# A change to a kernel

A Trainium2 kernel in raw Bass. Each change is traced through the code before it is run; then its result is given, and at the end why.

## The inputs

From the reference program:

~~~python
D_MODEL = 2048
BATCH = 1
SEQ = 256
DEPTH = 2
D_MIX = D_MODEL
HEAD_DIM = 128
N_HEADS_A = 8
N_HEADS_B = 8
D_A = N_HEADS_A * HEAD_DIM
D_B = N_HEADS_B * HEAD_DIM
IDX_HEADS = 16
IDX_DIM = 64
TOPK_MAX = 256
Q_BLOCK = 128
RET_CHUNK = 128
N_BUCKETS = 32
MAX_EXACT = 16
MAX_DISTANCE = 128
ROPE_BASE = 10000.0
EPS = 1e-6
IN_SIZES = (D_A, HEAD_DIM, HEAD_DIM, D_A, IDX_HEADS * IDX_DIM, IDX_DIM, IDX_HEADS, D_B, D_B, D_B, D_B)
N_IN = 2 * D_A + 2 * HEAD_DIM + IDX_HEADS * IDX_DIM + IDX_DIM + IDX_HEADS + 4 * D_B
DEPTH_2 = 1
PLE_DIM = 256
D_CONV = D_MODEL // 2
CONV_K = 3
D_REC = D_MODEL // 2
HG_HEAD_DIM = 128
HG_HEADS = D_REC // HG_HEAD_DIM
HG_VDIM = D_REC // HG_HEADS
CHUNK = 64
LB_FLOOR = 1e-30
IN_SPLITS = [D_CONV, D_CONV, D_CONV, D_CONV,
             D_REC, D_REC, D_REC, D_REC,
             D_MODEL, D_MODEL]
IN_COLS = sum(IN_SPLITS)
_drawn_inputs = setup_inputs
def setup_inputs(seed=0):
    out = dict(first_inputs(seed))
    for name, value in second_inputs(seed + 1).items():
        if name != "x":
            out[name + "_2"] = value
    return out
def setup_inputs(seed=0):
    import zlib
    import numpy as np
    out = dict(_drawn_inputs(seed))
    spreads = {}
    factors = {'q_norm_gain': 8.0,
     'k_norm_gain': 8.0,
     'ret_norm_gain': 4.968,
     'norm_mix_g_2': 4.236,
     'hg_norm_g_2': 64.0,
     'ple_norm_g_2': 64.0,
     'final_norm_g_2': 7.743,
     'p_2': 8.0,
     'w_ple_gate_2': 8.0,
     'w_ple_proj_2': 8.0}
    for name, (base, spread) in spreads.items():
        noise = np.random.default_rng([zlib.crc32(name.encode()), seed]).standard_normal(out[name].shape)
        drawn = base * np.exp(spread * noise) if base else spread * noise
        out[name] = __import__('jax').numpy.asarray(drawn.astype(out[name].dtype))
    for name, factor in factors.items():
        out[name] = (out[name] * factor).astype(out[name].dtype)
    return out
~~~

## The kernel

This version passes the check below. Parts that the changes do not touch are left out, as marked.

~~~python
from contextlib import ExitStack, contextmanager
import math
import numpy as np
import concourse.bass as bass
from concourse import mybir
F32 = mybir.dt.float32
F32R = mybir.dt.float32r
I32 = mybir.dt.int32
U8 = mybir.dt.uint8
ALU = mybir.AluOpType
ACT = mybir.ActivationFunctionType
AX = mybir.AxisListType.X
ds = bass.ds
P = 128
D = 2048
S = 256
M = S // P
KT = D // P
DEPTH = 2
HD = 128
NH = 8
DA = NH * HD
IH, ID = 16, 64
TOPK = min(256, S // 4)
NB = 32
# ... lines 26 to 28 left out
CH = 512
# ... lines 30 to 35 left out
WI = KI + ID
QB = WI + IH
KB = QB + DA
VB = KB + DA
GB = VB + DA
N_IN = GB + DA
NCH = N_IN // CH
TAIL = N_IN - NCH * CH
IN2 = 6 * D
C_ID = 0
C_MASK = C_ID + P
C_INV = C_MASK + 2 * P
C_QG = C_INV + HD // 2
C_KG = C_QG + M * NH
C_B = C_KG + M * NH
# ... lines 51 to 53 left out
C_N = C_PW + 2
V1 = {"b_mod": (0, 96), "norm_gain": (96, 32)}
# ... lines 56 to 59 left out
    _at += _k
# ... lines 61 to 66 stand in the diff
    k[:, C_ID:C_ID + P] = np.eye(P)
# ... lines 68 to 88 left out
class Seen:
    def __init__(self, eng, sem, start=0):
        self.eng, self.sem, self.n, self.i, self.per, self.base = eng, sem, start, None, 0, 0
    def wait(self, more=1):
        self.n += more
        self.eng.wait_ge(self.sem, self.n + self.base if self.i is None else self.i * self.per + (self.base + self.n))
# ... lines 95 to 101 stand in the diff
        for s, n in per.items():
            s.i, s.per, s.base, s.n = i, n, s.n, 0
        yield i
        for s, n in per.items():
            assert s.n == n, (s.sem, s.n, n)
            s.i, s.n, s.base = None, s.base + turns * n, 0
def bc(ap, n):
    return ap.unsqueeze(len(ap.shape)).broadcast_to([*ap.shape, n])
def build(nc, x, c, positions, rel_bias, norm_gain, w_mod, b_mod, w_in, q_norm_gain, k_norm_gain, ret_norm_gain,
# ... lines 111 to 113 left out
    with ctx:
        def sb(name, shape, dt=F32):
            return ctx.enter_context(nc.sbuf_tensor(name, shape, dt))
        def sem(name):
            return ctx.enter_context(nc.semaphore(name))
        xres = sb("xres", [P, M, D])
        ht_hi = sb("ht_hi", [P, KT, S], F32R)
        ht_lo = sb("ht_lo", [P, KT, S], F32R)
        proj = sb("proj", [P, M, 8192])
        raw = sb("raw", [P, RAW, 4, CH])
        w_hi = sb("w_hi", [P, SPL, 2, CH], F32R)
        w_lo = sb("w_lo", [P, SPL, 2, CH], F32R)
        scr = sb("scr", [P, 6144])
        kst = sb("kst", [P, C_N])
        lvm = sb("lvm", [P, 5, P], U8)
        vcol = sb("vcol", [P, P + NV2])
        modc = sb("modc", [P, DEPTH * 48])
        acol = sb("acol", [P, DEPTH * KT])
# ... lines 132 to 139 left out
        mv = proj[:, 0, N_IN + 296:N_IN + 304].rearrange("p (n k) -> p n k", n=4)
        ident = kst[:, C_ID:C_ID + P]
        maskt = kst[:, C_MASK:C_MASK + 2 * P]
# ... lines 143 to 161 stand in the diff
            return vcol[:, P + V2[n][0] + i:P + V2[n][0] + i + k]
        bias = scr[:, 0:3072].rearrange("p (h k) -> p h k", h=NH)
        lb_s = scr[:, 3072:3840].rearrange("p (b k) -> p b k", b=2)
# ... lines 165 to 167 left out
        ttmp = scr[:, 5888:6144]
# ... lines 169 to 195 left out
        tps = ctx.enter_context(nc.psum_tensor("tps", [P, 2, CH], F32))
        sps = ctx.enter_context(nc.psum_tensor("sps", [P, 2, CH], F32))
        gates = nc.dram_tensor("gates", (DEPTH * KT, P), F32, kind="Internal").ap()
        s_const = sem("s_const")
        s_x = sem("s_x")
        s_vec = sem("s_vec")
        s_pos = sem("s_pos")
        s_rb = sem("s_rb")
# ... lines 204 to 206 left out
        raw_landed = [sem(f"raw_landed{j}") for j in range(RAW)]
        hi_ready = sem("hi_ready")
        raw_read = sem("raw_read")
# ... lines 210 to 213 left out
        act_link = sem("act_link")
# ... lines 215 to 227 stand in the diff
        rstd_ready = sem("rstd_ready")
# ... lines 229 to 234 left out
        k_ready = sem("k_ready")
# ... lines 236 to 303 left out
        x_rows = x[0].rearrange("(m p) d -> p m d", p=P)
# ... lines 305 to 307 left out
        wm = [ktiles(w_mod[l]) for l in range(DEPTH)]
        wi = [ktiles(w_in[l]) for l in range(DEPTH)]
        wo = [ktiles(w_out[l]) for l in range(DEPTH)]
# ... lines 311 to 313 left out
        def full(w):
            return lambda j, col, n: w[:, 4 * j:4 * j + 4, ds(col, n)]
        def two(j, col, n):
            return (wa2 if j < 2 else wb2)[:, 4 * (j % 2):4 * (j % 2) + 4, ds(col, n)]
        REC, GATES, CONV = 4096, 8192, 0
# ... lines 319 to 321 left out
        def _(sp):
            free = Seen(sp, raw_read)
            sp.dma_start(vcol[0:96, 0:P], b_mod.rearrange("l (k p) -> (l k) p", p=P)).then_inc(s_vec, 16)
            sp.dma_start(vcol[96:128, 0:P], norm_gain.rearrange("l (k p) -> (l k) p", p=P)).then_inc(s_vec, 16)
            for name, ap in (("c", c), ("norm_mix_g_2", norm_mix_g_2), ("hg_norm_g_2", hg_norm_g_2),
# ... lines 327 to 330 left out
                sp.dma_start(xn[o:o + k, 0, 0, :], ap.rearrange("l (k p) -> (l k) p", p=P)).then_inc(s_vec, 16)
# ... lines 332 to 357 stand in the diff
            with loop(sp, 4, {free: 8}) as i:
                pieces(two, i * CH, CH)
            with loop(sp, 4, {free: 8}) as i:
# ... lines 361 to 363 left out
            for j in range(RAW):
                free.wait(2)
                sp.dma_start(raw[:, j, 0:2, :], wp2[:, :, j * CH:(j + 1) * CH]).then_inc(raw_landed[j], 16)
            sp.wait_ge(fin_ready, 2)
            sp.dma_start(out_rows, proj[:, :, 0:D]).then_inc(s_out, 16)
            sp.wait_ge(s_out, 16)
        @block.tensor
        def _(pe):
            pe.sem_inc(split_used, SPL)
            pe.sem_inc(turned, 2)
            pe.sem_inc(mod_summed, 2)
            pe.sem_inc(qi_turned, 2)
            pe.sem_inc(qn_turned, 2)
# ... lines 377 to 386 stand in the diff
                        if x % group == 0:
                            taken.wait()
                        lo.wait()
                        for u, kt in enumerate(kts):
                            for m in range(M):
                                hi_m, lo_m = (a[:, kt, m * P:(m + 1) * P] for a in (ht_hi, ht_lo))
                                start, stop = x % group == 0 and u == 0, x % group == group - 1 and u == len(kts) - 1
                                o = acc[:, buf, m, 0:width]
                                pe.matmul(o, hi_m, w_hi[:, slot, u, 0:width], start=start, stop=False)
# ... lines 396 to 405 stand in the diff
                        body(i + 1, False)
                elif turns == 1:
                    body(0, True)
# ... lines 409 to 414 stand in the diff
                with loop(pe, n, {t_in: 2, t_lo: 2}):
                    for b in range(2):
                        t_in.wait()
                        t_lo.wait()
                        for m in range(M):
                            tr = pe.transpose(tps[:, b, m * P:(m + 1) * P], xn[:, b, m, :], ident)
                        tr.then_inc(turned, 1)
            pe.wait_ge(s_vec, 16 * 11)
# ... lines 423 to 450 stand in the diff
                for m in range(M):
                    pe.transpose(tps[:, 0, m * P:(m + 1) * P], xn[:, 0, m, :], ident)
                    tr = pe.transpose(tps[:, 0, S + m * P:S + (m + 1) * P], xn[:, 1, m, :], ident)
                tr.then_inc(k_turned, 1)
            def index_scores():
                ktt.wait()
                with loop(pe, 4, {qin: 2, qit: 1, dots: 4}):
                    for b in range(2):
                        qin.wait()
                        for m in range(M):
                            tr = pe.transpose(tps[:, 0, b * S + m * P:b * S + (m + 1) * P], xn[:, b, m, :], ident)
                        tr.then_inc(qi_turned, 1)
# ... lines 463 to 470 left out
            def sparse_heads():
                with loop(pe, 4, {qn: 2, qtr: 2, prb: 2, ptr: 2, yr: 2}):
                    for b in range(2):
                        qn.wait()
                        for m in range(M):
                            tr = pe.transpose(tps[:, b, m * P:(m + 1) * P], xn[:, b, m, :], ident)
# ... lines 477 to 495 left out
            def retention():
                with loop(pe, 4, {rd: 2, rq: 2, rs: 2, rt: 2}) as i:
                    for b in range(2):
                        rd.wait()
                        for w in range(2):
                            for m in range(M):
                                tr = pe.transpose(tps[:, b, w * S + m * P:w * S + (m + 1) * P], rqk[:, b, w, m, :], ident)
                        tr.then_inc(rqk_turned, 1)
# ... lines 504 to 515 left out
                                  stop=True).then_inc(ret_out, 1)
# ... lines 517 to 524 stand in the diff
                retention()
# ... lines 526 to 532 stand in the diff
                hx2.wait()
# ... lines 534 to 571 left out
            def conv():
                with loop(pe, 4, {cin: 2, cy: 2}):
                    for b in range(2):
                        cin.wait()
                        cy.wait()
                        for m in range(M):
                            pe.transpose(tps[:, b, m * P:(m + 1) * P], xn[:, b, m, :], ident)
                            tr = pe.transpose(tps[:, b, S + m * P:S + (m + 1) * P], lgc[:, b, m, :], ident)
# ... lines 580 to 583 left out
            for col, n in W2_PARTS:
                if col == GATES:
                    gemm(n // 2, chunk_halves(2), 8, side=hgrn,
                         side_per={s: 2 for s in (hin, hx1, hx2, hat_r, haxr, hyr)})
# ... lines 588 to 605 left out
            t_lo.rest(2)
            gemm(1, [(j, (0, 1)) for j in range(4)], 1)
# ... lines 608 to 621 stand in the diff
            def link(ins):
# ... lines 623 to 657 stand in the diff
                        t_out.wait()
# ... lines 659 to 667 left out
            def row_sums(n_x):
# ... lines 669 to 671 left out
                linked.wait(2)
                act.activation(st[:, 2:4], st[:, 0:2], ACT.Sqrt, bias=eps, scale=1.0 / D).then_inc(root_ready, 1)
            act.wait_ge(vec_turned, 1)
            link(act.activation(vcol[:, :], tps[:, 0, 0:P + NV2], ACT.Copy))
            act.activation(v2("c", 0, KT), v2("c", 0, KT), ACT.Silu).then_inc(vec_ready, 1)
            act.wait_ge(rot_ready, 1)
            act.activation(cs[:, 1, :, :], ang, ACT.Sin).then_inc(rot_done, 1)
# ... lines 679 to 713 stand in the diff
                act.activation(proj[:, :, GB:GB + DA], proj[:, :, GB:GB + DA], ACT.Silu).then_inc(ga_ready, 1)
                rr.wait()
                act.activation(st[:, 24:42], st[:, 4:22], ACT.Sqrt, bias=eps, scale=1.0 / HD).then_inc(root_ready, 1)
                ktn.wait()
                act.activation(kit, tps[:, 0, 0:S], ACT.Copy)
                act.activation(ktile, tps[:, 0, S:2 * S], ACT.Copy, scale=v2("k_norm_gain", l)).then_inc(kt_ready, 1)
                with loop(act, 4, {qtn: 2, dr: 4}):
                    qtn.wait(2)
                    act.activation(qt, tps[:, 0, :].rearrange("p (b t) -> p b t", b=2), ACT.Copy).then_inc(qit_ready, 1)
# ... lines 723 to 726 left out
                with loop(act, 4, {qnt: 2, mx: 2, pbt: 2}):
# ... lines 728 to 737 left out
                    for b in range(2):
                        pbt.wait()
                        act.activation(pt[:, b, :], tps[:, b, 0:384], ACT.Copy).then_inc(pt_ready, 1)
                with loop(act, 4, {rqt_t: 2, rout: 2, rvar: 1}) as i:
# ... lines 742 to 745 left out
                    for b in range(2):
                        rout.wait()
                        for m in range(M):
                            r = act.activation(ro[:, b, m, :], sps[:, b, m * P:(m + 1) * P], ACT.Copy,
                                               scale=kst[:, ds(C_QG + m * NH + 2 * i + b, 1)])
                        r.then_inc(ret_taken, 1)
                    rvar.wait()
# ... lines 753 to 758 stand in the diff
            xr.wait(4)
            row_sums(2)
            turn(KT // 2, scale=v2("norm_mix_g_2", 0, KT))
            hgt, hgf, hgd1, hgd2, hga, hgo = (Seen(act, s) for s in (hg_turned, hg_f, hg_d1, hg_d2, hg_a, hg_o))
            hgt.skip(1)
            def hgrn_cross():
                hga.wait()
                act.activation(hax, tps[:, 0, 0:P], ACT.Copy).then_inc(hg_axr, 1)
            def hgrn_squares():
                hgo.wait()
                for m in range(M):
                    act.activation(hy[:, m, :], tps[:, 1, S + m * P:S + (m + 1) * P], ACT.Square,
                                   scale=HD ** -0.5, accum_out=st[:, m:m + 1]).then_inc(hg_ss, 1)
# ... lines 772 to 833 left out
            for m in range(M):
                act.activation(proj[:, m, 0:D], xres[:, m, :], ACT.Square, accum_out=st[:, m:m + 1]).then_inc(act_link, 1)
            linked.wait(2)
            act.activation(st[:, 2:4], st[:, 0:2], ACT.Sqrt, bias=eps, scale=1.0 / D).then_inc(root_ready, 1)
# ... lines 838 to 843 stand in the diff
            dve.sem_inc(logits_ready, 2)
            dve.sem_inc(yb_ready, 2)
            dve.sem_inc(hg_y, 1)
            dve.sem_inc(cv_y, 2)
            dve.sem_inc(cv_lo, 2)
            linked = Seen(dve, dve_link)
            def link(ins):
                ins.then_inc(dve_link, 1)
                linked.wait()
# ... lines 853 to 859 stand in the diff
                    evac(g, b)
# ... lines 861 to 871 stand in the diff
                        if side:
                            side(t, x, first)
                body(0, True)
                if turns > 1:
# ... lines 876 to 887 stand in the diff
                if bias is not None:
                    per.update({linked: 2, t_lo: 2})
                else:
                    t_lo.skip(2 * n)
                with loop(dve, n, per) as i:
                    for b in range(2):
                        t_hi.wait()
                        at = ds(kt0 + 2 * i + b, 1)
# ... lines 896 to 906 left out
                            r = dve.tensor_tensor(o, tps[:, b, 0:S], h, ALU.subtract)
# ... lines 908 to 914 stand in the diff
                r = dve.tensor_scalar(ang[:, m, :], kst[:, C_INV:C_INV + HD // 2], pcol[:, m:m + 1], None, ALU.mult)
# ... lines 916 to 927 left out
            dve.tensor_tensor(ang_n, ang, ang_n, ALU.min).then_inc(rot_ready, 1)
            for m in range(M):
                o = slice(0, P) if m == 0 else slice(P, 384)
                r = dve.tensor_scalar(rel[:, o], prow[:, 0:(m + 1) * P], pcol[:, m:m + 1], -1.0, ALU.subtract, ALU.mult)
            link(r)
            link(dve.tensor_scalar(bucket, rel, 0.0, float(EXACT), ALU.max, ALU.min))
# ... lines 934 to 942 stand in the diff
            dve.wait_ge(lb_exp, 1)
            link(dve.reciprocal(lb_t[:, 0, :], lb_t[:, 1, :]))
            link(dve.tensor_tensor(lb_t[:, 0, :], lb_t[:, 0, :], lb_t[:, 1, :], ALU.mult))
            link(dve.tensor_tensor(lb_t[:, 1, :], lb_t[:, 0, :], lb_t[:, 0, :], ALU.subtract))
# ... lines 947 to 979 stand in the diff
            gar, xfree, mbr = Seen(dve, ga_ready), Seen(dve, x_ready), Seen(dve, idx_causal)
            mbd = Seen(dve, mb_ready)
# ... lines 982 to 991 stand in the diff
                for m in range(M):
                    link(dve.tensor_tensor(sq, proj[:, m, 0:DA + HD], proj[:, m, 0:DA + HD], ALU.mult))
                    r = dve.tensor_reduce(st[:, 4 + 9 * m:13 + 9 * m], sq.rearrange("p (h d) -> p h d", d=HD), AX, ALU.add)
# ... lines 995 to 1072 left out
                def gated(g, b):
                    xfree.wait()
                    dve.tensor_tensor(proj[:, 1, b * 1024:(b + 1) * 1024].rearrange("p (m n) -> p m n", m=M),
                                      acc[:, b, :, :],
# ... lines 1077 to 1083 stand in the diff
            hsg, hln, hwr, har, hrt = (Seen(dve, s) for s in (hg_sig, hg_ln, hg_w, hg_a, hg_rstd))
            bsc = hb.rearrange("p (m t) -> p m t", m=M)
            lfs = hs[:, 0:S].rearrange("p (m t) -> p m t", m=M)
            def hgrn_merge():
                har.wait()
                for r in range(5):
                    dve.sem_inc(dve_passed, 1)
                    src = (sps[:, r // 2, r % 2 * S:(r % 2 + 1) * S] if r < 4 else tps[:, 1, 0:S])\
# ... lines 1092 to 1165 left out
            def merge(g, b):
                gt = proj[:, :, ds(4096 + b * 2048 + (g - b) * (CH // 2), CH)]
# ... lines 1168 to 1170 left out
            def add_x(g, b):
                xs = xres[:, :, ds(g * CH, CH)]
                dve.tensor_tensor(xs, acc[:, b, :, :], xs, ALU.add).then_inc(acc_taken, 1)
# ... lines 1174 to 1182 left out
            dve.tensor_tensor(xres[:, :, :], xres[:, :, :], proj[:, :, 0:D], ALU.add).then_inc(x_ready, 1)
# ... lines 1184 to 1186 left out
            for m in range(M):
                dve.scalar_tensor_tensor(proj[:, m, 0:D], xres[:, m, :], st[:, 22 + m:23 + m], proj[:, 0, 4096:6144],
                                         ALU.mult, ALU.mult).then_inc(fin_ready, 1)
# ... lines 1190 to 1209 stand in the diff
            idr, slr, yr, ybr = Seen(pool, idx_ready), Seen(pool, sel_ready), Seen(pool, y_ready, 2), Seen(pool, yb_ready, 2)
# ... lines 1211 to 1222 left out
            def causal(t, fill, done):
                for m in range(M):
                    o = t[:, 0:P] if m == 0 else t[:, P:384]
                    pool.affine_select(out=o, in_=o, compare_op=ALU.is_ge, fill=fill, base=m * P,
                                       pattern=[[-1, (m + 1) * P]], channel_multiplier=1).then_inc(done, 1)
            xs = Seen(pool, acc_taken, 2)
# ... lines 1229 to 1234 stand in the diff
                    r = pool.tensor_copy(xn[:, 0, :, 64 * e:64 * e + 64], proj[:, :, KI:KI + ID])
                r.then_inc(k_ready, 1)
                rstd.wait()
                rs9 = st[:, 4:22].rearrange("p (m h) -> p m h", m=M)
                pool.tensor_tensor(xn[:, 1, :, :], proj[:, :, KA:KA + HD], bc(rs9[:, :, 8], HD), ALU.mult)\
                    .then_inc(k_ready, 1)
# ... lines 1241 to 1337 left out
def kernel(**inputs):
# ... lines 1339 to 1342 left out
    consts, levels = constants()
    for name, a in [(n, np.ascontiguousarray(inputs[n])) for n in _INS] + [("consts", consts), ("levels", levels)]:
        arrays["in_" + name] = a
        args.append(nc.dram_tensor("in_" + name, a.shape, mybir.dt.from_np(a.dtype), kind="ExternalInput").ap())
# ... lines 1347 to 1350 left out
~~~

## The check

Each version is built for the chip and then run in the instruction-level simulator with its race detector on. The run must end, and the outputs must be finite and agree with the reference within bounds. A version can fail by a data race, a semaphore race, a deadlock, NaN or inf, wrong values, a read of memory that it has not written, or a refusal by the build. The simulator fills memory that was never written with NaN and refuses most reads of bytes that still belong to an earlier tile. The race detector takes semaphore waits and drains, with what follows from them, as order. Queue order serves between TensorE's matmuls and transposes, except in the row-tile case below; on another engine it does not order a compute instruction's write after an earlier compute instruction's read, whatever the distance. It also counts as data races, when nothing orders them, two engines on one PSUM bank and 32-partition quadrant, reads included; two matmuls from different row tiles of one tiling mode into one bank and quadrant; and two Pool instructions in which different Q7 cores both read or both write the same 16 partitions, the cores being counted from each operand's start partition. A wait on an engine's compute instruction covers its earlier compute instructions. Most reads of SBUF or PSUM bytes last written under another tensor's name are refused, padding included.

## Change 1, to the kernel above

~~~diff
--- before.py
+++ after.py
@@ -61,6 +61,7 @@
 NV2 = _at
 LEVELS = 7
 RAW = 4
+B_FIRST = 12
 SPL = 4
 def constants():
     k = np.zeros((P, C_N), np.float32)
@@ -95,7 +96,8 @@
     def skip(self, n):
         self.n += n
     def rest(self, n):
-        self.eng.wait_ge(self.sem, self.n + n)
+        self.wait(n)
+        self.n -= n
 @contextmanager
 def loop(eng, turns, per):
     with eng.Fori(0, turns) as i:
@@ -143,19 +145,19 @@
         eps = kst[:, C_EPS:C_EPS + 1]
         ones = kst[:, C_MASK + P:C_MASK + P + 1]
         ones128 = kst[:, C_MASK + P:C_MASK + 2 * P]
-        macc = proj[:, 0, 0:4096].rearrange("p (b e n) -> p b e n", b=2, e=4)
-        onehot = proj[:, 1, 0:6144].bitcast(mybir.dt.bfloat16).rearrange("p (b k) -> p b k", b=NB)
-        btmp = proj[:, 0, 4096:7168].rearrange("p (h k) -> p h k", h=NH)
-        bucket = proj[:, 0, 7168:7552]
-        rel = proj[:, 0, 7552:7936]
-        prow_i = proj[:, 1, 6144:6400].bitcast(I32)
-        prow = proj[:, 1, 6400:6656]
-        rbt = proj[:, 1, 6656:6912]
-        pcol_i = proj[:, 1, 6912:6914].bitcast(I32)
-        pcol = proj[:, 1, 6914:6916]
-        ang = proj[:, 1, 6916:7044].rearrange("p (m d) -> p m d", m=M)
-        ang_n = proj[:, 1, 7044:7172].rearrange("p (m d) -> p m d", m=M)
-        lb_t = proj[:, 1, 7172:7188].rearrange("p (a h) -> p a h", a=2)
+        macc = scr[:, 3072:5120].rearrange("p (b e n) -> p b e n", b=2, e=2)
+        rbt = scr[:, 5120:5376]
+        onehot = proj[:, 1, QB + 1024:N_IN].bitcast(U8).rearrange("p (b k) -> p b k", b=NB)
+        btmp = proj[:, 0, QB + 1024:N_IN].rearrange("p (b h k) -> p b h k", b=2, h=NH // 2)
+        bucket = proj[:, 0, 2048:2432]
+        rel = proj[:, 0, 2432:2816]
+        prow_i = proj[:, 1, 2048:2304].bitcast(I32)
+        prow = proj[:, 1, 2304:2560]
+        pcol_i = proj[:, 1, 2560:2562].bitcast(I32)
+        pcol = proj[:, 1, 2562:2564]
+        ang = proj[:, 1, 2564:2692].rearrange("p (m d) -> p m d", m=M)
+        ang_n = proj[:, 1, 2692:2820].rearrange("p (m d) -> p m d", m=M)
+        lb_t = proj[:, 1, 2820:2836].rearrange("p (a h) -> p a h", a=2)
         def v1(n, i=0, k=1):
             return vcol[:, V1[n][0] + i:V1[n][0] + i + k]
         def v2(n, i=0, k=1):
@@ -215,13 +217,13 @@
         pool_link = sem("pool_link")
         mod_summed = sem("mod_summed")
         mod_taken = sem("mod_taken")
-        mod_ready = sem("mod_ready")
         gate_turned = sem("gate_turned")
         gate_rows = sem("gate_rows")
         gate_out = sem("gate_out")
         gate_bc = sem("gate_bc")
         onehot_ready = sem("onehot_ready")
-        onehot_used = sem("onehot_used")
+        bias_product_ready = sem("bias_product_ready")
+        bias_added = sem("bias_added")
         rot_ready = sem("rot_ready")
         sums_ready = sem("sums_ready")
         root_ready = sem("root_ready")
@@ -332,26 +334,32 @@
             o, k = V2["conv_w_2"]
             sp.dma_start(xn[o:o + k, 0, 0, :], conv_w_2[0].rearrange("t (k p) -> (t k) p", p=P)).then_inc(s_vec, 16)
             sp.dma_start(kst[:, :], consts).then_inc(s_const, 16)
-            sp.dma_start(scr[:, 3072:3712], levels.rearrange("p n t -> p (n t)")).then_inc(s_const, 16)
+            sp.dma_start(scr[:, 5376:6016], levels.rearrange("p n t -> p (n t)")).then_inc(s_const, 16)
             def pieces(src, col, n, width=CH, kts=4):
                 for j in range(RAW):
                     free.wait(2)
                     sp.dma_start(raw[:, j, 0:kts, 0:width], src(j, col, width)).then_inc(raw_landed[j], 16)
-            for l in range(DEPTH):
-                with loop(sp, 12, {free: 8}) as i:
-                    pieces(full(wm[l]), i * CH, CH)
-                if l == 0:
-                    sp.dma_start(xres[:, :, :], x_rows).then_inc(s_x, 16)
-            sp.wait_ge(gate_rows, 1)
-            sp.dma_start(gates.rearrange("(l k) p -> k l p", l=DEPTH),
-                         ttmp[0:KT, 0:DEPTH * P].rearrange("k (l p) -> k l p", l=DEPTH)).then_inc(gate_out, 16)
-            sp.wait_ge(gate_out, 16)
-            for l in range(DEPTH):
-                with loop(sp, NCH, {free: 8}) as i:
-                    pieces(full(wi[l]), i * CH, CH)
-                pieces(full(wi[l]), NCH * CH, CH, width=TAIL)
-                with loop(sp, 4, {free: 8}) as i:
-                    pieces(full(wo[l]), i * CH, CH)
+            def with_mod(src, col, mod, mod_col):
+                for j in range(4):
+                    for n, (w, at) in enumerate(((src, col), (mod, mod_col))):
+                        slot = (2 * j + n) % RAW
+                        free.wait(2)
+                        sp.dma_start(raw[:, slot, :, :], w(j, at, CH)).then_inc(raw_landed[slot], 16)
+            with loop(sp, 8, {free: 8}) as i:
+                pieces(full(wm[0]), i * CH, CH)
+            with loop(sp, 4, {free: 16}) as i:
+                with_mod(full(wi[0]), i * CH, full(wm[0]), 2 * D + i * CH)
+            with loop(sp, NCH - 4, {free: 16}) as i:
+                with_mod(full(wi[0]), (i + 4) * CH, full(wm[1]), i * CH)
+            pieces(full(wi[0]), NCH * CH, CH, width=TAIL)
+            with loop(sp, 2, {free: 24}) as i:
+                with_mod(full(wo[0]), i * 2 * CH, full(wm[1]), (NCH - 4 + i) * CH)
+                pieces(full(wo[0]), i * 2 * CH + CH, CH)
+            with loop(sp, NCH, {free: 8}) as i:
+                pieces(full(wi[1]), i * CH, CH)
+            pieces(full(wi[1]), NCH * CH, CH, width=TAIL)
+            with loop(sp, 4, {free: 8}) as i:
+                pieces(full(wo[1]), i * CH, CH)
             for col, n in W2_PARTS:
                 with loop(sp, n, {free: 8}) as i:
                     pieces(full(wi2), col + i * CH, CH)
@@ -377,10 +385,10 @@
             pe.sem_inc(rqk_turned, 2)
             pe.sem_inc(hg_turned, 1)
             pe.sem_inc(cv_turned, 2)
-            lo = Seen(pe, raw_read, 8 + 8 * 12 * DEPTH)
+            lo = Seen(pe, raw_read, 8)
             taken = Seen(pe, acc_taken)
             t_in, t_lo = Seen(pe, turn_in), Seen(pe, turn_lo)
-            def gemm(turns, halves, group, width=CH, side=None, side_per=None):
+            def gemm(turns, halves, group, width=CH, side=None, side_per=None, mods=0, drain=True):
                 def body(t, first):
                     for x, (slot, kts) in enumerate(halves):
                         buf = x // group % 2
@@ -396,10 +404,18 @@
                                 pe.matmul(o, hi_m, w_lo[:, slot, u, 0:width], start=False, stop=False)
                                 mm = pe.matmul(o, lo_m, w_hi[:, slot, u, 0:width], start=False, stop=stop)
                         mm.then_inc(split_used, 1)
+                        if x // 8 < mods and x % 8 == 7:
+                            lo.wait(2)
+                            mod_sums(mod_buf(x // 8, mods))
+                        elif x // 8 < mods and x % 2:
+                            lo.skip(2)
                         if side:
                             side(t, x, first)
-                taken.rest(2)
-                per = {taken: len(halves) // group, lo: len(halves)}
+                if drain:
+                    taken.rest(2)
+                per = {taken: len(halves) // group, lo: len(halves) + 8 * mods}
+                if mods:
+                    per[m_taken] = mods
                 if side:
                     body(0, True)
                     with loop(pe, turns - 1, {**per, **side_per}) as i:
@@ -409,6 +425,8 @@
                 else:
                     with loop(pe, turns, per) as i:
                         body(i, False)
+            def mod_buf(n, mods):
+                return n % 2
             def chunk_halves(n):
                 return [(h % SPL, (2 * h, 2 * h + 1)) for h in range(8)] * n
             def turn(n):
@@ -423,28 +441,24 @@
             pe.wait_ge(s_const, 32)
             pe.transpose(tps[:, 0, 0:P], vcol[:, 0:P], ident)
             pe.transpose(tps[:, 0, P:P + NV2], xn[0:NV2, 0, 0, :], ident[0:NV2, 0:NV2]).then_inc(vec_turned, 1)
-            m_sum, m_taken = Seen(pe, raw_read, 8), Seen(pe, mod_taken)
-            for l in range(DEPTH):
-                with loop(pe, 6, {m_sum: 16, m_taken: 2}):
-                    for b in range(2):
-                        m_sum.wait(8)
-                        m_taken.wait()
-                        for j in range(4):
-                            for e in range(4):
-                                mm = pe.matmul(tps[:, b, j:j + 1], macc[:, b, e, j * P:(j + 1) * P], ones,
-                                               start=e == 0, stop=e == 3)
-                        mm.then_inc(mod_summed, 1)
-            pe.wait_ge(mod_ready, 1)
-            for l in range(DEPTH):
-                tr = pe.transpose(tps[0:KT, 0, l * P:(l + 1) * P], modc[:, l * 48 + 32:l * 48 + 48], ident)
-            tr.then_inc(gate_turned, 1)
-            pe.wait_ge(gate_rows, 1)
+            m_taken = Seen(pe, mod_taken)
+            def mod_sums(b):
+                m_taken.wait()
+                for j in range(4):
+                    for e in range(2):
+                        mm = pe.matmul(tps[:, 1, j:j + 1], macc[:, b, e, j * P:(j + 1) * P], ones,
+                                       start=e == 0, stop=e == 1)
+                mm.then_inc(mod_summed, 1)
+            with loop(pe, 4, {lo: 16, m_taken: 2}):
+                for b in range(2):
+                    lo.wait(8)
+                    mod_sums(b)
             ktt, dots = Seen(pe, kt_ready), Seen(pe, dots_used, 0)
             qin, qit = Seen(pe, qi_ready), Seen(pe, qit_ready)
             qn, qtr, prb, ptr, yr = (Seen(pe, s) for s in (qn_ready, qt_ready, probs_ready, pt_ready, y_ready))
             rq, rs, rt = (Seen(pe, s) for s in (rqt_ready, rst_ready, ret_taken))
             rd = Seen(pe, rot_done, 2)
-            kr = Seen(pe, k_ready)
+            kr, gt = Seen(pe, k_ready), Seen(pe, gate_rows)
             def sparse_keys():
                 taken.rest(2)
                 kr.wait(2)
@@ -517,8 +531,12 @@
             for l in range(DEPTH):
                 turn(KT // 2)
                 t_lo.rest(2)
-                gemm(NCH // 2, chunk_halves(2), 8)
-                gemm(1, chunk_halves(1), 8, width=TAIL)
+                gemm(NCH // 2, chunk_halves(2), 8, mods=2 * (l == 0))
+                gemm(1, chunk_halves(1), 8, width=TAIL, drain=False)
+                m_taken.rest(1)
+                taken.rest(2)
+                pe.transpose(tps[0:KT, 0, 0:P], modc[:, l * 48 + 32:l * 48 + 48], ident).then_inc(gate_turned, 1)
+                gt.wait()
                 sparse_keys()
                 index_scores()
                 sparse_heads()
@@ -526,7 +544,7 @@
                 rt.rest(2)
                 turn(KT // 2)
                 t_lo.rest(2)
-                gemm(2, chunk_halves(2), 8)
+                gemm(2, chunk_halves(2), 8, mods=int(l == 0))
             hin, hx1, hx2, hat_r, haxr, hyr = (Seen(pe, s) for s in (hg_in, hg_x1, hg_x2, hg_at, hg_axr, hg_y))
             def hgrn_scores():
                 hx1.wait()
@@ -608,14 +626,14 @@
         @block.scalar
         def _(act):
             act.sem_inc(acc_taken, 2)
-            act.sem_inc(mod_taken, 2)
             act.sem_inc(ret_taken, 2)
             act.dma_start(prow_i, positions.partition_broadcast(P)).then_inc(s_pos, 16)
             for m in range(M):
                 act.dma_start(pcol_i[:, m:m + 1], positions[0].rearrange("(m p o) -> m p o", p=P, o=1)[m])\
                    .then_inc(s_pos, 16)
             act.dma_start(rbt, rel_bias.rearrange("b h -> (b h)").partition_broadcast(P)).then_inc(s_rb, 16)
-            landed = [Seen(act, s, 16 * 12 * DEPTH) for s in raw_landed]
+            act.dma_start(xres[:, :, :], x_rows).then_inc(s_x, 16)
+            landed = [Seen(act, s, 16 * 8) for s in raw_landed]
             slot_free = Seen(act, split_used)
             results = Seen(act, split_used, SPL)
             t_out = Seen(act, turned, 2)
@@ -623,35 +641,47 @@
                 ins.then_inc(act_link, 1)
                 linked.wait()
             linked = Seen(act, act_link)
-            def split(turns, nh, group, width=CH, halves=2, evac=None, side=None, side_per=None):
+            pending = []
+            def split(turns, nh, group, width=CH, halves=2, evac=None, side=None, side_per=None, mods=0,
+                      flush=True):
                 gb = nh // group
+                late, pending[:] = list(pending), []
                 def take(g, b):
                     results.wait(group)
                     evac(g, b)
                 def body(t, first):
                     for x in range(nh):
                         j = x // halves % RAW
+                        if x // 8 < mods:
+                            j = 2 * j % RAW
+                            if x % halves == 0:
+                                landed[j + 1].skip(16)
                         if x % halves == 0:
                             landed[j].wait(16)
                         slot_free.wait()
                         act.activation(w_hi[:, x % SPL, :, 0:width],
                                        raw[:, j, 2 * (x % halves):2 * (x % halves) + 2, 0:width],
                                        ACT.Copy).then_inc(hi_ready, 1)
-                        if evac and x % group == min(3, group - 1) and not (first and x < group):
+                        if x % group == min(3, group - 1):
                             g = x // group - 1
-                            take(t * gb + g, g % 2)
+                            if evac and not (first and x < group):
+                                take(t * gb + g, g % 2)
+                            if first and x < group and late:
+                                late[0]()
                         if side:
                             side(t, x, first)
                 body(0, True)
                 if turns > 1:
                     per = {slot_free: nh, results: nh if evac else 0, **(side_per or {})}
-                    per.update({s: 16 * nh // (RAW * halves) for s in landed})
+                    per.update({s: 16 * nh // (RAW * halves) + 16 * mods for s in landed})
                     with loop(act, turns - 1, per) as i:
                         body(i + 1, False)
-                if evac:
+                if not evac:
+                    results.skip(turns * nh)
+                elif flush:
                     take(turns * gb - 1, (turns * gb - 1) % 2)
                 else:
-                    results.skip(turns * nh)
+                    pending.append(lambda: take(turns * gb - 1, (turns * gb - 1) % 2))
             def turn(n, kt0=0, scale=None, bias=None):
                 with loop(act, n, {t_out: 2}) as i:
                     for b in range(2):
@@ -679,35 +709,56 @@
             act.activation(cs[:, 0, :, :], ang_n, ACT.Sin, bias=kst[:, C_HPI:C_HPI + 1]).then_inc(rot_done, 1)
             act.wait_ge(lb_stats, 1)
             act.activation(lb_t[:, 1, :], lb_t[:, 0, :], ACT.Exp).then_inc(lb_exp, 1)
-            m_sum = Seen(act, mod_summed, 2)
-            for l in range(DEPTH):
-                with loop(act, 6, {m_sum: 2}) as i:
-                    for b in range(2):
-                        m_sum.wait()
-                        act.activation(modc[:, ds(l * 48 + 8 * i + 4 * b, 4)], tps[:, b, 0:4], ACT.Copy)\
-                           .then_inc(mod_taken, 1)
-            act.wait_ge(gate_turned, 1)
-            act.activation(ttmp[0:KT, :], tps[0:KT, 0, 0:DEPTH * P], ACT.Copy).then_inc(gate_rows, 1)
+            oh, added = Seen(act, onehot_ready), Seen(act, bias_added)
+            def bias_product(bucket_at, h):
+                if h == 0:
+                    oh.wait()
+                if h % 4 == 0:
+                    added.wait()
+                r = act.activation(btmp[:, h // 4, h % 4, :], onehot[:, ds(bucket_at, 1), :].rearrange("p a k -> p (a k)"),
+                                   ACT.Copy, scale=rbt[:, ds(bucket_at * NH + h, 1)])
+                if h % 4 == 3:
+                    r.then_inc(bias_product_ready, 1)
+            act.wait_ge(s_rb, 16)
+            with loop(act, B_FIRST, {oh: 1, added: 2}) as i:
+                for h in range(NH):
+                    bias_product(i, h)
+            per_turn = (NB - B_FIRST) // 4
+            def bias_side(t, x, first):
+                for k in range(x * per_turn * NH // 16, (x + 1) * per_turn * NH // 16):
+                    bias_product(t * per_turn + B_FIRST + k // NH, k % NH)
             rr, ktn, qtn, dr = (Seen(act, s) for s in (sums_ready, k_turned, qi_turned, dots_ready))
             qtn.skip(2)
             qnt, mx, pbt = Seen(act, qn_turned, 2), Seen(act, max_ready), Seen(act, probs_turned)
             rqt_t, rout, rvar = Seen(act, rqk_turned, 2), Seen(act, ret_out), Seen(act, ret_var)
-            def to_proj(width=CH, col0=0, func=ACT.Copy, base=0):
+            gtu, grd, gout = Seen(act, gate_turned), Seen(act, gate_rows), Seen(act, gate_out)
+            def bias_done():
+                act.wait_ge(bias_added, 2 + 2 * NB)
+            def to_proj(width=CH, col0=0, func=ACT.Copy, base=0, wait=None):
                 def evac(g, b):
+                    if wait:
+                        wait()
                     act.activation(proj[:, :, ds(base + g * CH, width)], acc[:, b, :, 0:width], func)\
                        .then_inc(acc_taken, 1)
                 return evac
             for l in range(DEPTH):
                 if l == 0:
                     act.wait_ge(s_x, 16)
-                    act.wait_ge(mod_ready, 1)
-                    act.wait_ge(gate_out, 16)
                 else:
                     xr.wait(4)
                 row_sums(l)
                 turn(KT // 2, scale=acol[:, l * KT:(l + 1) * KT], bias=modc[:, l * 48:l * 48 + KT])
-                split(NCH // 2, 16, 8, evac=to_proj())
+                if l == 0:
+                    split(4, 16, 8, evac=to_proj(), mods=2, flush=False, side=bias_side,
+                          side_per={oh: per_turn, added: 2 * per_turn})
+                    split(NCH // 2 - 4, 16, 8, evac=to_proj(base=8 * CH, wait=bias_done), mods=2, flush=False)
+                else:
+                    split(NCH // 2, 16, 8, evac=to_proj(), flush=False)
                 split(1, 8, 8, width=TAIL, evac=to_proj(TAIL, base=NCH * CH))
+                gtu.wait()
+                act.activation(ttmp[0:KT, 0:P], tps[0:KT, 0, 0:P], ACT.Copy).then_inc(gate_rows, 1)
+                grd.wait()
+                act.dma_start(gates[l * KT:(l + 1) * KT, :], ttmp[0:KT, 0:P]).then_inc(gate_out, 16)
                 linked.skip(0)
                 act.wait_ge(acc_taken, 2 + (NCH + 1 + 4) * l + NCH + 1)
                 act.activation(proj[:, :, GA:GA + DA], proj[:, :, GA:GA + DA], ACT.Silu).then_inc(ga_ready, 1)
@@ -753,6 +804,7 @@
                     act.activation(st[:, 0:4], mv[:, :, 1], ACT.Sqrt, bias=eps).then_inc(ret_root, 1)
                 turn(NH // 2)
                 turn(NH // 2, kt0=NH, scale=v2("ret_norm_gain", l * NH, NH))
+                gout.wait(16)
                 act.dma_start(proj[:, 0, 0:D], gates[l * KT:(l + 1) * KT, :].rearrange("k p -> (k p)")
                               .partition_broadcast(P)).then_inc(gate_bc, 16)
                 split(2, 16, 8)
@@ -838,6 +890,7 @@
         @block.vector
         def _(dve):
             dve.sem_inc(raw_read, 8)
+            dve.sem_inc(mod_taken, 1)
             dve.sem_inc(turn_lo, 2)
             dve.sem_inc(dots_used, 2)
             dve.sem_inc(y_ready, 2)
@@ -853,7 +906,7 @@
             hi = Seen(dve, hi_ready)
             results = Seen(dve, split_used, SPL)
             t_hi, t_lo = Seen(dve, turn_hi), Seen(dve, turn_lo)
-            def split(turns, nh, group, width=CH, halves=2, evac=None, side=None, side_per=None):
+            def split(turns, nh, group, width=CH, halves=2, evac=None, side=None, side_per=None, mods=0):
                 gb = nh // group
                 def take(g, b):
                     results.wait(group)
@@ -861,11 +914,19 @@
                 def body(t, first):
                     for x in range(nh):
                         j = x // halves % RAW
+                        if x // 8 < mods:
+                            j = 2 * j % RAW
                         hi.wait()
-                        inc = 2 // halves
                         dve.tensor_tensor(w_lo[:, x % SPL, :, 0:width],
                                           raw[:, j, 2 * (x % halves):2 * (x % halves) + 2, 0:width],
                                           w_hi[:, x % SPL, :, 0:width].bitcast(F32), ALU.subtract).then_inc(raw_read, 1)
+                        own.skip(1)
+                        if x % halves == 0:
+                            m_land[j].skip(16)
+                        if x // 8 < mods and x % 8 == 3 and not (first and x < 8):
+                            mod_take(t * mods + x // 8 - 1 + mod_at[0])
+                        if x // 8 < mods and x % 2:
+                            mod_piece(x // 8 % 2, x % 8 // 2, j + 1)
                         if evac and x % group == min(3, group - 1) and not (first and x < group):
                             g = x // group - 1
                             take(t * gb + g, g % 2)
@@ -876,12 +937,19 @@
                     per = {hi: nh, results: nh if evac else 0, **(side_per or {})}
                     if evac in owners:
                         per.update(owners[evac])
+                    per.update({s: 16 * nh // (RAW * halves) + 16 * mods for s in m_land})
+                    per[own] = nh + 8 * mods
+                    if mods:
+                        per.update({m_free: mods, m_sum: mods})
                     with loop(dve, turns - 1, per) as i:
                         body(i + 1, False)
                 if evac:
                     take(turns * gb - 1, (turns * gb - 1) % 2)
                 else:
                     results.skip(turns * nh)
+                if mods:
+                    mod_take(turns * mods - 1 + mod_at[0])
+                    mod_at[0] += turns * mods
             owners = {}
             def turn(n, kt0=0, scale=None, bias=None):
                 per = {t_hi: 2}
@@ -908,7 +976,7 @@
                         r.then_inc(turn_lo, 1)
             dve.wait_ge(s_pos, 48)
             dve.wait_ge(s_const, 32)
-            dve.tensor_copy(lvm[:, :, :], scr[:, 3072:3712].rearrange("p (n t) -> p n t", t=P))
+            dve.tensor_copy(lvm[:, :, :], scr[:, 5376:6016].rearrange("p (n t) -> p n t", t=P))
             dve.tensor_copy(prow, prow_i)
             link(dve.tensor_copy(pcol, pcol_i))
             for m in range(M):
@@ -934,9 +1002,6 @@
             for j in range(1, NB - EXACT):
                 thr = math.ceil(EXACT * (MAXD / EXACT) ** (j / (NB - EXACT)))
                 link(dve.scalar_tensor_tensor(bucket, rel, float(thr), bucket, ALU.is_ge, ALU.add))
-            with loop(dve, NB, {}) as i:
-                dve.tensor_tensor(onehot[:, ds(i, 1), :].rearrange("p a k -> p (a k)"), bucket,
-                                  kst[:, ds(C_B + i, 1)].broadcast_to([P, 384]), ALU.is_equal).then_inc(onehot_ready, 1)
             dve.wait_ge(vec_ready, 1)
             lp = v2("lb_param_2", 0, NH)
             dve.tensor_tensor(lb_t[:, 0, :], lp, lp, ALU.subtract).then_inc(lb_stats, 1)
@@ -947,33 +1012,46 @@
             link(dve.tensor_scalar(lb_t[:, 1, :], lb_t[:, 1, :], 0.0, 1.0 - 1e-6, ALU.max, ALU.min))
             dve.tensor_scalar(lbc[:, 0:NH], lb_t[:, 1, :], -1.0, 1.0, ALU.mult, ALU.add)
             link(dve.tensor_scalar(lbc[:, NH:2 * NH], lb_t[:, 1, :], 1e-30, None, ALU.max))
-            m_free = Seen(dve, mod_summed)
+            m_free, m_sum = Seen(dve, mod_summed), Seen(dve, mod_summed, 2)
             m_land = [Seen(dve, s) for s in raw_landed]
-            m_prev = Seen(dve, raw_read, 7)
-            for l in range(DEPTH):
-                per = {m_free: 2, m_prev: 16}
-                per.update({s: 32 for s in m_land})
-                with loop(dve, 6, per):
-                    for b in range(2):
-                        m_free.wait()
-                        for j in range(RAW):
-                            m_land[j].wait(16)
-                            for u in range(2):
-                                m_prev.wait()
-                                for e in (2 * u, 2 * u + 1):
-                                    kt = 4 * j + e
-                                    ck = v2("c", kt)
-                                    if j == 0:
-                                        r = dve.tensor_scalar(macc[:, b, e, :], raw[:, j, e, :], ck, None, ALU.mult)
-                                    else:
-                                        r = dve.scalar_tensor_tensor(macc[:, b, e, :], raw[:, j, e, :], ck,
-                                                                     macc[:, b, e, :], ALU.mult, ALU.add)
-                                r.then_inc(raw_read, 1)
-            dve.wait_ge(mod_ready, 1)
-            for l in range(DEPTH):
-                r = dve.scalar_tensor_tensor(acol[:, l * KT:(l + 1) * KT], modc[:, l * 48 + KT:l * 48 + 2 * KT], 1.0,
-                                             v1("norm_gain", l * KT, KT), ALU.add, ALU.mult)
-            link(r)
+            own = Seen(dve, raw_read, 8)
+            mod_at = [8]
+            def mod_piece(b, q, slot):
+                if q == 0:
+                    m_free.wait()
+                m_land[slot].wait(16)
+                for u in range(2):
+                    if q or u:
+                        own.rest(0)
+                    for e in range(2):
+                        kt = 4 * q + 2 * u + e
+                        if q == 0 and u == 0:
+                            r = dve.tensor_scalar(macc[:, b, e, :], raw[:, slot, 2 * u + e, :], v2("c", kt), None, ALU.mult)
+                        else:
+                            r = dve.scalar_tensor_tensor(macc[:, b, e, :], raw[:, slot, 2 * u + e, :], v2("c", kt),
+                                                         macc[:, b, e, :], ALU.mult, ALU.add)
+                    r.then_inc(raw_read, 1)
+                    own.skip(1)
+            def mod_take(cm):
+                m_sum.wait()
+                dve.tensor_tensor(modc[:, ds(cm * 4, 4)], tps[:, 1, 0:4], vcol[:, ds(V1["b_mod"][0] + cm * 4, 4)],
+                                  ALU.add).then_inc(mod_taken, 1)
+            def onehots(first):
+                for k in range(4):
+                    dve.tensor_tensor(onehot[:, ds(first + k, 1), :].rearrange("p a k -> p (a k)"), bucket,
+                                      kst[:, ds(C_B + first + k, 1)].broadcast_to([P, 384]), ALU.is_equal)\
+                       .then_inc(onehot_ready, 1)
+            def mod_turn(i, first):
+                for b in range(2):
+                    for q in range(4):
+                        mod_piece(b, q, q)
+                        if q == 1 and not (first and b == 0):
+                            mod_take(2 * i + b - 1)
+                    onehots(i * 8 + 4 * b)
+            mod_turn(0, True)
+            with loop(dve, 3, {m_free: 2, m_sum: 2, own: 16, **{s: 32 for s in m_land}}) as i:
+                mod_turn(i + 1, False)
+            mod_take(7)
             root, accs = Seen(dve, root_ready), Seen(dve, acc_taken, 2)
             rl, sc, lbr, prb, ho = (Seen(dve, s) for s in (relu_ready, scores_ready, lb_ready, probs_ready, heads_out))
             du, rsr, rtk, rrt = Seen(dve, dots_used, 1), Seen(dve, rs_ready), Seen(dve, ret_taken, 2), Seen(dve, ret_root)
@@ -982,10 +1060,14 @@
             def row_scale():
                 root.wait()
                 dve.reciprocal(st[:, 22:24], st[:, 2:4]).then_inc(rstd_ready, 1)
+            mtk = Seen(dve, mod_taken, 1)
             for l in range(DEPTH):
+                mtk.wait(8 if l == 0 else 16)
+                link(dve.scalar_tensor_tensor(acol[:, l * KT:(l + 1) * KT], modc[:, l * 48 + KT:l * 48 + 2 * KT], 1.0,
+                                              v1("norm_gain", l * KT, KT), ALU.add, ALU.mult))
                 row_scale()
                 turn(KT // 2, scale=acol[:, l * KT:(l + 1) * KT], bias=modc[:, l * 48:l * 48 + KT])
-                split(NCH // 2, 16, 8)
+                split(NCH // 2, 16, 8, mods=2 * (l == 0))
                 split(1, 8, 8, width=TAIL)
                 accs.wait(NCH + 1)
                 sq = scr[:, 3840:3840 + DA + HD]
@@ -1077,7 +1159,7 @@
                                       proj[:, 0, ds(g * CH, CH)].unsqueeze(1).broadcast_to([P, M, CH]),
                                       ALU.mult).then_inc(acc_taken, 1)
                 owners[gated] = {xfree: 2}
-                split(2, 16, 8, evac=gated)
+                split(2, 16, 8, evac=gated, mods=int(l == 0))
                 accs.skip(4)
             row_scale()
             turn(KT // 2, scale=v2("norm_mix_g_2", 0, KT))
@@ -1190,20 +1272,21 @@
         @block.gpsimd
         def _(pool):
             pool.sem_inc(x_ready, 2)
+            pool.sem_inc(bias_added, 2)
             linked = Seen(pool, pool_link)
             def link(ins):
                 ins.then_inc(pool_link, 1)
                 linked.wait()
+            prod, badd = Seen(pool, bias_product_ready), Seen(pool, bias_added)
+            def bias_sum(n):
+                with loop(pool, n, {prod: 2, badd: 2}):
+                    for b in range(2):
+                        prod.wait()
+                        badd.wait()
+                        o = bias[:, 4 * b:4 * b + 4, :]
+                        pool.tensor_tensor(o, o, btmp[:, b, :, :], ALU.add).then_inc(bias_added, 1)
             link(pool.memset(scr[:, 0:3072], 0.0))
-            pool.wait_ge(s_rb, 16)
-            oh = Seen(pool, onehot_ready)
-            with loop(pool, NB, {oh: 1, linked: 2}) as i:
-                oh.wait()
-                link(pool.tensor_tensor(btmp, onehot[:, ds(i, 1), :].broadcast_to([P, NH, 384]),
-                                        bc(rbt[:, ds(i * NH, NH)], 384), ALU.mult))
-                link(pool.tensor_tensor(bias, bias, btmp, ALU.add))
-            pool.wait_ge(mod_taken, 2 + 12 * DEPTH)
-            pool.tensor_tensor(modc[:, :], modc[:, :], v1("b_mod", 0, 96), ALU.add).then_inc(mod_ready, 1)
+            bias_sum(B_FIRST)
             xfree = Seen(pool, turned)
             rstd, accs = Seen(pool, rstd_ready), Seen(pool, acc_taken, 2)
             qif, qnf, lbf, rqf = (Seen(pool, s) for s in (qi_turned, qn_turned, logits_ready, rqk_turned))
@@ -1229,6 +1312,8 @@
             for l in range(DEPTH):
                 rstd.wait()
                 turn(KT // 2, x_tile)
+                if l == 0:
+                    bias_sum(NB - B_FIRST)
                 accs.wait(NCH + 1)
                 xfree.rest(2)
                 for e in range(2):
~~~

### Trace

1. Hunks, in order.
- `B_FIRST = 12`; `rest` becomes a wait followed by a subtraction.
- `macc` and `rbt` move into `scr`, and the levels staging moves within it; `onehot` becomes U8; `btmp` gets two halves; the small tables move to `proj` columns 2048 to 2836.
- `mod_ready` and `onehot_used` go; `bias_product_ready` and `bias_added` come.
- SP interleaves `w_mod` pieces with `w_in`/`w_out` pieces.
- PE `gemm` gains `mods` and `drain`; `mod_sums` writes `tps[:, 1, 0:4]`; gate transposes are per layer.
- ACT: bias products, deferred evacuation (`pending`), gate DMA per layer.
- DVE: `mod_piece`, `mod_take`, `onehots`, the `own` counter.
- Pool: `bias_sum` in two parts.

2. Layout. KI = 3328, WI = 3392, QB = 3408, KB = 4432, N_IN = 7504, NCH = 14, TAIL = 336. `QB + 1024:N_IN` is 4432:7504, which is 3072 words. As U8 that is 12288 = 32·384 for `onehot`; as fp32 it is 2·4·384 for `btmp`. In `scr`: bias 0:3072, macc 3072:5120, rbt 5120:5376, levels 5376:6016. These are disjoint; `ttmp` at 5888 overlaps only the levels, which DVE copies to `lvm` at the start.

3. Do the modulation chunks reach the right columns? The first loop gives 8 chunks, `split(NCH // 2, ..., mods=2)` gives 14, and the output split gives 2, so 24 = 2·12. SP sends `wm[0]` columns 0 to 7, then 8 to 11, then `wm[1]` 0 to 9, then 10 and 11. The `mod_take` indices are: at t=0, x=11, 0+1-1+8 = 8; at t=1, x=3, 2+0-1+8 = 9; after the loop, 14-1+8 = 21. Then `mod_at` is 22, giving 22 and 23. All agree.

4. Raw slots. `with_mod` uses slots 0,1,2,3,0,1,2,3. DVE and ACT take `j = 2 * j % RAW`, which is 0,2,0,2, and the modulation pieces use `j + 1`. A `mods=2` turn lands four pieces per slot: 64 = 32 + 32. A `mods=1` turn gives slots 0 and 2 32+16 and slots 1 and 3 32+16, so 48 = 32 + 16. ACT starts at `16 * 8` = 128, which equals 4 turns of 32. The loop assertions hold.

5. `raw_read` order. DVE on an odd x increments once for `w_lo`, then twice in `mod_piece`. PE waits 1, then skips 2, or waits 2 at x%8 == 7. SP's release order w, mod, w, mod equals DVE's increment order, so piece n is issued after piece n-4 was read. ACT's read of a slot precedes the DVE read through `hi`.

6. Is the accumulation into `macc` ordered on DVE? `own.rest(0)` waits for every earlier increment before each later pair; only q=0,u=0 has no such wait, and that one, which overwrites, stands behind `m_free.wait()` (for chunk 23 see step 7). `own` counts 16 per early turn and `nh + 8 * mods` in a split, matching the skips.

7. Can chunk 23 overwrite `macc` while PE still reads chunk 22? With mods=1 the buffer is `x // 8 % 2` = 0 for both, and `m_free` starts at 0 with 2 seeded, so chunk 23 waits only for 24, meaning chunk 21 summed. That wait is too weak by itself. However, its first piece runs at t=1, x=1 after `hi.wait()`. ACT's `slot_free` there is the 18th of the gemm, needing four seeds plus matmuls x=0 to 13. `mod_sums` stands after x=7 in PE order, and the wait on x=13 covers it. Ordered. In the mods=2 gemm the buffers alternate, and the count is exact.

8. PSUM bank `tps[:, 1]`. PE waits `m_taken` (one seed from `dve.sem_inc(mod_taken, 1)`), so each `mod_sums` follows the preceding DVE read. PE and DVE therefore do not meet in the bank. The four column groups run one after another, so each `start` clears nothing that still accumulates: the Trainium skill's PSUM page says a `first_mm` clears bits over the bank, not data. Before the layer's later transposes, `m_taken.rest(1)` waits 23 at l=0 and 25 at l=1. Before the l=1 turn, `mtk.wait(16)` reaches 25 = 1+24, then `rstd_ready` leads through Pool's `xn` to PE.

9. Who orders `modc` and `acol` for ACT now that `mod_ready` is gone? DVE waits `mtk` (9 = 1+8 at l=0, columns 0 to 31), links the `acol` write, then `row_scale` increments `rstd_ready`. Pool, PE's `turned` and ACT's `t_out` follow. Gate columns 32 to 47 come from chunks 8 to 11, before `rest(1)`; layer 1's come from 20 to 23, covered by 25.

10. Bias pipeline. Product n waits `bias_added` ≥ n+1, so half n-2 was added; Pool's sum n waits its own n-2 likewise, and the memset is linked. The early loop covers 12 buckets. The side calls make 40 products per turn for 4 turns, 20 buckets, with `oh: 5` and `added: 10`. DVE makes 32 one-hots in `mod_turn`, which needs only PE and SP, not ACT. Pool runs `bias_sum(20)` after its transposes are fed. No cycle appears.

11. When does evacuation overwrite `onehot` and `btmp`? The first split, including its late group 7, ends at column 4096. The second begins at 4096 with `wait=bias_done`: `bias_added` ≥ 66 = 2+64, so every product was read by Pool and its ACT reads completed, because a wait on an engine's compute instruction covers its earlier compute instructions. `ang` and `lb_t` at 2564 to 2836 finish before one-hots and products that ACT has awaited. The output of `row_sums` is in lines left out.

12. Deferred take. The first split takes 7 groups in its loop, and its last at the second split's x=3; the second does the same into the tail. Tail group 14 in buffer 0 waits `acc_taken` ≥ 15, so groups 0 to 12 are taken; ACT may still read buffer 1, other banks. `results` totals agree, and `taken.rest(2)` reaches 17 = 2+15.

13. Gate path. ACT copies bank 0 after `gtu`, `grd.wait()` orders the DMA after the copy, and `gout.wait(16)` precedes the broadcast. DVE's `ttmp` use, if it lies in the bias form of `turn`, comes next at l=1, behind `gate_bc`. Those lines are left out.

14. Operand legality. ACT reads U8 with a `[P, 1]` fp32 scale, and Pool touches only SBUF. The ScalarE pages state no U8 limit. `rbt` is awaited by `s_rb`; `xres` by `s_x`, and then through the `rstd` chain. `sq` at `scr` 3840:4992 overlaps `macc`, but `accs.wait(NCH + 1)` comes after all of that gemm's sums.

15. Weighing. No printed line gives a fault. The riskiest access is chunk 23's overwrite of `macc` buffer 0, closed by `slot_free.wait()` through `hi.wait()`. The remaining risk lies in hidden scratch uses of `scr` and `row_sums`. The forecast is a pass.

Verdict before the run: it passes the check (chance of passing: 82 in 100).

### Result

The version failed with a data race.

~~~text
RaceCondition: Single-core race (core 0)
READ(raw) without proper synchronization with prior op WRITE(raw) that updates raw_landed2 to 608, but this READ only waited on raw_landed2 >= 592. The prior op is SDMA packets on HWDGE queue of SP (qSPDynamicHW) engines 0,1,2,3,4,5,6,7,8,9,10,11,12,13,14,15 (#163 on engine 0).
Prior Instruction I-300 :  SP DMACopy out=[dt.float32@raw_set+4096:[[8192, 128], [512, 4], [1, 512]], R64[SP_bcreg0_lo:SP_bcreg0_hi]] in=[dt.float32@in_w_out_set:R[SP_tmp_298][[2048, 128], [262144, 4], [1, 512]], R64[SP_bcreg0_lo:SP_bcreg0_hi]] queue=qSPDynamicHW mode=Copy oob_is_err=True cce_op=AluOpType.bypass single_packet=False ant_dge_precooked=True  update:S[raw_landed2]+=16
Current Instruction I-8754 : DVE TensorTensor wait:S[hi_ready]>=123 out=[dt.float32r@w_lo_set+2048:[[4096, 128], [1, 1024]]] in=[dt.float32@raw_set+4096:[[8192, 128], [1, 1024]], dt.float32@w_hi_set+2048:[[4096, 128], [1, 1024]]] op=AluOpType.subtract  update:S[raw_read]++1
~~~

## Trying a fix

The DVE subtraction of `w_lo` reads raw slot 2 after `hi_ready` >= 123, but only `raw_landed2` >= 592 stands behind it. Slot 2 has 128 from eight chunks, 448 from seven `mods=2` turns and 16 from the tail: 592. `hi_ready` 123 is 112 + 8 + 3, so x=2 of the first output turn. SP's `with_mod` puts that `w_out` piece in slot 2, at 608. PE and DVE received `mods=int(l == 0)`; ACT's `split(2, 16, 8)` did not. ACT therefore takes j=1, waits on `raw_landed1` and rounds a `w_mod` piece, while DVE takes j=2 behind ACT's increment. DVE relies on `hi` for the landing, so ACT must use the same slot map. Passing `mods` there does it; a DVE wait would leave `w_hi` wrong. The other changed splits agree.

~~~diff
--- before.py
+++ after.py
@@ -808,5 +808,5 @@
                 act.dma_start(proj[:, 0, 0:D], gates[l * KT:(l + 1) * KT, :].rearrange("k p -> (k p)")
                               .partition_broadcast(P)).then_inc(gate_bc, 16)
-                split(2, 16, 8)
+                split(2, 16, 8, mods=int(l == 0))
             xr.wait(4)
             row_sums(2)
~~~

ACT now waits on slots 0, 2, 0, 2 and skips the modulation pieces in 1 and 3, then takes 0 to 3. Each slot counts 48 per turn, which equals 32 + 16, so the loop's assertion holds and layer 1 starts from the right totals. `pending` is empty there. Chunks 22 and 23 now run past this point for the first time; scratch uses of `scr` 3072:5120 in lines left out remain the main risk. A pass is likely. Chance of passing: 82 in 100.

The patched version passed the check.

The run confirms the one-line patch: the version passed the simulator's check, and it was not run on a chip. The patch cures the fault. ACT takes the slots that SP fills with `w_out` and DVE reads, so its landing waits and its `w_hi` data are both right. It gives up no part of the change. The forecast's worry about `scr` 3072:5120 did not come true in this run.

## Why change 1 failed

The deciding rule comes from the Trainium skill's DMA page: only the full completion count of a DMA's semaphore says that its data has landed. A wait on another slot's semaphore, for a piece issued earlier, therefore does not cover the read, on a chip either. Before the change modulation was a separate pass, and in the output split both engines took j = 0, 1, 2, 3, so ACT's wait through `hi` covered DVE.

The trace in hindsight. Step 4 went wrong. It says "DVE and ACT take `j = 2 * j % RAW`" and that a `mods=1` turn's counts hold, without looking up ACT's call. The diff prints it as an unchanged context line, `split(2, 16, 8)`, a few lines below `gout.wait(16)`. With `mods=0` ACT counts 16·16/8 = 32 per slot and turn, against 48 landed. The loop assertion passes because ACT's own waits also make 32, so it proves nothing about SP. From then on ACT's waits would lag too: 656 after the split, against 688 landed.

Step 5 falls with it: "ACT's read of a slot precedes the DVE read through `hi`" is false in this split, as from x=2 to x=7 of a turn the two read different slots. Step 15's "No printed line gives a fault" is false as well. Step 7's ordering still holds, since ACT's `slot_free` count does not depend on `mods`; the patched version keeps the weak `m_free` wait there and passed.

To carry over. When a flag changes a shared buffer's slot order, look up the flag in every engine's call, unchanged context lines included, and compare each consumer's per-turn count with what the producer lands. Where one engine skips a DMA semaphore, check that the engine it leans on waits for that same landing in that same slot before it signals.
